# Two-layer transformer with mixed token mixers and product-key expert layers

A Trainium2 kernel in Tile, and a series of changes to it. Each change is traced through the code, then its result is given.

`build` traces two layers over `NT = 5` tiles of 128 tokens; each layer runs the mixers, a routing step and an expert layer. Routing picks 16 experts for each of 8 heads per token. For the `NL = 4` tiles, `clear_gates` zeroes the DRAM tensor `Gd` with DMAs from the Scalar queue, and `scatter_gates` then adds each gate into it by an indirect DMA from GpSimd, one DMA per column `k`. `a_chunk` computes expert activations, which a DMA stores to `gad`, and `v_phase` loads `gad[c]` and `Gd[c]`, multiplies them and accumulates matmuls in PSUM, while tile `PT` instead gathers expert rows with `gather_u` and `gather_v`. Tile derives the waits from the tracked accesses; the sixteen additions of one head, one per column, are placed in one no-dependency group.

## The inputs

The reference program's inputs, by name, type and shape:

~~~text
x_prompt: float32 [1, 128, 1024]
x_sample: float32 [1, 512, 1024]
c: float32 [1, 1024]
cache_win_k: float32 [1, 2, 128, 2, 64]
cache_win_v: float32 [1, 2, 128, 2, 64]
cache_diff_k: float32 [1, 2, 128, 4, 2, 32]
cache_diff_v: float32 [1, 2, 128, 4, 64]
c_ctx: float32 [1024]
w_mod: float32 [2, 1024, 6144]
b_mod: float32 [2, 6144]
w_in: float32 [2, 1024, 2048]
w_out: float32 [2, 1024, 1024]
chunk_w: float32 [2, 4, 128, 128]
chunk_b: float32 [2, 4, 128]
win_sink: float32 [2, 4]
diff_lam_q: float32 [2, 2, 32]
diff_lam_k: float32 [2, 2, 32]
diff_subln_g: float32 [2, 64]
pool_w: float32 [2, 4, 64, 64]
pool_scale: float32 [2, 256]
ln_g: float32 [2, 2, 1024]
ln_b: float32 [2, 2, 1024]
peer_wq: float32 [2, 1024, 1024]
peer_keys: float32 [2, 2, 128, 64]
peer_u: float32 [2, 16384, 1024]
peer_v: float32 [2, 16384, 1024]
~~~

## The kernel

This version passes the check below. Parts that the changes do not touch are left out, as marked.

~~~python
import math
import numpy as np
import concourse.bass as bass
from concourse import mybir
F32 = mybir.dt.float32
F32R = mybir.dt.float32r
BF16 = mybir.dt.bfloat16
I32 = mybir.dt.int32
U32 = mybir.dt.uint32
AF = mybir.ActivationFunctionType
OP = mybir.AluOpType
AX = mybir.AxisListType
PSUM = bass.MemoryType.PSUM
DRAM = bass.MemoryType.DRAM
D = 1024
DEPTH = 2
NT = 5
NL = 4
PT = 4
TOK = NT * 128
GRID_W = 64
POOL_SIZES = (2, 4, 8, 16)
ALPHA = (2 * DEPTH) ** 0.25
EPS = 1e-5
NEG = -1e30
LOWEST = -3.0e38
QK_B = 384
HPERM = (0, 2, 1, 3)
TAIL = 3
PTL = 0
WG = 2
XV = ()
PLAN = 'VVPVVVPVVPVVVVVV'
WMB = 12
KLAG = 2
XA = 3
NP = (0, 2)
KV = (4, 5, 6, 7)
NCH = 128
ORDER = (4, 0, 1, 2, 3)
LAG = 1
ASPLIT = 112
# ... lines 43 to 45 left out
DELAY = 12
LEAD = 48
MODN = 9
MID = 32
IDLE = 1
NS = 0
MD = (4, 5, 6, 7)
LOV = 0
POOLB = 4
XB = 7
XS = 2
WENG = 1
EB = 6
GV = 4
APOOL = 12
ETB = 2
VT = 2
RC = (0.7, 1, 1)
RB = (0, 1, 1)
RP = (0, 0.2, 0.2)
FILL = (3, 2, 2)
CS = 32 ** -0.5
def build(tc, nc, I, O, dbg=None):
    V, S, G, T = nc.vector, nc.scalar, nc.gpsimd, nc.tensor
    load = nc.sync.dma_start
    def mm(out, l, r, start, stop):
        return T.matmul(out, l, r, start=start, stop=stop, skip_group_check=True)
    def bcast_rows(src, n):
        return bass.AP(tensor=src.tensor, offset=src.offset, ap=[[0, 128], [1, n]])
    per = tc.alloc_tile_pool(name="per", bufs=1)
    strm = tc.alloc_tile_pool(name="strm", bufs=1)
    dram = tc.alloc_tile_pool(name="scratch", bufs=1, space=DRAM)
    ps_pool = tc.alloc_tile_pool(name="ps", bufs=1, space=PSUM)
# ... lines 79 to 81 left out
    def bank(pool, name):
        return pool.tile([128, 512], F32, name=name, bufs=2)
    def p1():
        return bank(ps_pool, "p1")
    def pacc():
        return bank(ps_pool, "pa")
    def sbank():
        turn[0] += 1
        return p1() if turn[0] % 2 else bank(extra[0], "sx")
    def p2():
        turn[0] += 1
        pool = extra[0] if PA[0] and turn[0] % 2 else ps_pool
        return pool.tile([128, 1024], F32, name="p2", bufs=1)
    def halves():
        ps = p2()
        return ps[:, :512], ps[:, 512:]
    def phase(name, wide):
        if extra[0]:
            extra[0].release()
        PA[0] = wide
        extra[0] = name and tc.alloc_tile_pool(name=name, bufs=1, space=PSUM, reuse_waits="tile")
    def raw_tile():
        return strm.tile([128, D], F32, name="raw", bufs=3)
    def hl_tile():
        return strm.tile([128, D], F32R, name="hl", bufs=10)
    cT = per.tile([128, 8, 2], F32, name="cT")
    load(cT, I["cT"])
    ident = per.tile([128, 128], F32, name="ident")
    nc.scalar.dma_start(ident, I["ident"])
    def x_tile(n, dt=F32):
        return per.tile([128, D], dt, name=f"x{n}", bufs=1)
    xs = [x_tile(n) for n in range(NT)]
    xd = [dram.tile([128, D], F32, name=f"xd{n}") for n in range(NT)]
    sT = per.tile([128, 8, 2], F32, name="sT")
    S.activation(sT, cT, AF.Silu)
    bmod = per.tile([128, DEPTH, 48], F32, name="bmod")
    load(bmod, I["bmod"])
    iota16 = per.tile([128, 16], F32, name="iota16")
    G.iota(iota16, pattern=[[1, 16]], base=0, channel_multiplier=0, allow_small_or_imprecise_dtypes=True)
    mhalf = per.tile([128, NT], F32, name="mhalf")
    G.memset(mhalf, -0.5)
    tokid = per.tile([128, NL], F32, name="tokid")
    G.iota(tokid, pattern=[[128, NL]], base=0, channel_multiplier=1, allow_small_or_imprecise_dtypes=True)
    masks = per.tile([128, 2, 128], BF16, name="masks")
    identb = per.tile([128, 128], BF16, name="identb")
    V.tensor_copy(identb, ident)
    Hhi = per.tile([128, 8, TOK], F32R, name="Hhi")
    Hlo = per.tile([128, 8, TOK], F32R, name="Hlo")
    lam = per.tile([128, DEPTH], F32, name="lam")
    nsink = per.tile([128, DEPTH, 4], F32, name="nsink")
    modT = [per.tile([128, 2, 48], F32, name=f"modT{l}") for l in range(DEPTH)]
    xsum = per.tile([128, NT, 2], F32, name="xsum")
    pscale = per.tile([128, DEPTH, 2], F32, name="pscale")
    chb = per.tile([128, DEPTH, 4], F32, name="chb")
    subg = per.tile([128, DEPTH, 64], F32, name="subg")
    def small_constants(sp):
# ... lines 138 to 143 left out
        mf = sp.tile([128, 2, 128], F32, name="mf")
        q(mf, I["masks"])
        V.tensor_copy(masks, mf)
        lq = sp.tile([128, DEPTH * 2, 32], F32, name="lq")
        lk = sp.tile([128, DEPTH * 2, 32], F32, name="lk")
# ... lines 149 to 151 left out
        ls = sp.tile([128, DEPTH, 2], F32, name="ls")
        V.tensor_reduce(ls, lq.rearrange("p (l j) d -> p l j d", j=2), axis=AX.X, op=OP.add)
        le = sp.tile([128, DEPTH, 2], F32, name="le")
        with tc.issue_after(pace[0].ins):
            S.activation(le, ls, AF.Exp)
        V.tensor_sub(lam, le[:, :, 1], le[:, :, 0])
# ... lines 158 to 161 left out
    def grp_of(n):
        return 1 if n < NL else 0
    def split(hi, lo, src, eng=None):
        S.activation(hi, src, AF.Copy)
        return (eng or V).tensor_sub(lo, src, hi.bitcast(F32))
    def sum_coefs(src, parts, jk):
        c = per.tile([128, 4], F32, name="cf", bufs=8)
        if len(parts) == 2:
            V.tensor_scalar(c[:, 0:1], parts[0], parts[1], -1.0 / D, op0=OP.add, op1=OP.mult)
        else:
            V.tensor_scalar(c[:, 0:1], parts[0], -1.0 / D, None, op0=OP.mult)
        S.activation(jk, src, AF.Square, bias=c[:, 0:1], accum_out=c[:, 1:2])
        G.tensor_scalar(c[:, 1:2], c[:, 1:2], 1.0 / D, EPS, op0=OP.mult, op1=OP.add)
        G.tensor_tensor(c[:, 1:2], c[:, 1:2], mhalf[:, 0:1], OP.pow)
        return c
    def first_norm(pool, n, l, part, pr):
        normalise(n, xs[n], part)
        modulate_T(n, l, 0, 8, xs[n], pr, xs[n])
    def normalise(n, xn, part):
        scale_shift(n, xn, hidden_coefs(n, part))
    def hidden_coefs(n, part):
        return sum_coefs(xs[n].rearrange("p (a b) -> p a b", a=8), [part], Hlo[:, :, n * 128:(n + 1) * 128])
    def scale_shift(n, xn, c):
        V.tensor_mul(c[:, 2:3], c[:, 0:1], c[:, 1:2])
        if NS:
            V.tensor_scalar(xn[:, :NS], xs[n][:, :NS], c[:, 0:1], c[:, 1:2], op0=OP.add, op1=OP.mult)
        S.activation(xn[:, NS:], xs[n][:, NS:], AF.Identity, bias=c[:, 2:3], scale=c[:, 1:2])
# ... lines 189 to 205 left out
    def modulate_T(n, *a):
        for _ in modulate_steps(n, *a):
            pass
    def load_pair(src, k, eng):
        raw = raw_tile()
        load(raw.rearrange("p (a b) -> p a b", a=2), src[:, 2 * k:2 * k + 2, :])
        wh, wl = hl_tile(), hl_tile()
        split(wh, wl, raw, eng or (G if k % 2 else V))
        return wh, wl
    def load_w(src, eng=None):
        return [load_pair(src, k, eng) for k in range(4)]
    def mm3_steps(ps, n, w):
        ts = slice(n * 128, (n + 1) * 128)
        for k in range(8):
            wh, wl = (t[:, (k % 2) * 512:(k % 2 + 1) * 512] for t in w[k // 2])
            mm(ps, Hhi[:, k, ts], wh, k == 0, False)
            yield
            mm(ps, Hhi[:, k, ts], wl, False, False)
            yield
            mm(ps, Hlo[:, k, ts], wh, False, k == 7)
            yield
    def mm3(ps, n, w):
        for _ in mm3_steps(ps, n, w):
            pass
    def load_mod(l, b, tile):
        w3 = tile.rearrange("p (a b) -> p a b", a=8)
        load(w3, I["wmod"][b])
        return w3
    def apply_mod(l, b0, ws, ps):
        n = len(ws)
        for i, w3 in enumerate(ws):
            for k in range(8):
                mm(ps[:, 2 * i:2 * i + 2], w3[:, k, :], sT[:, k, :], k == 0, k == 7)
        b1 = b0 + n
        finish_mod(l, b0, b1, ps[:, :2 * n].rearrange("p (b g) -> p g b", g=2))
    def mod_rows(P, ps=None):
        out = []
        for g in range(2):
            t = P.tile([128, D], F32, name="rowb", bufs=2)
# ... lines 245 to 251 left out
            else:
                nc.scalar.dma_start(t, bcast_rows(I["crow"][g], D))
                S.activation(t, t, AF.Silu)
            out.append(t)
        return out
    def mod_block(P, l, b, sB, bufs):
        w = P.tile([128, D], F32, name="wm", bufs=bufs)
        load(w, I["wmodT"][l, b])
        jk = P.tile([128, D], BF16, name="jk", bufs=1)
        dot_mod(w, l, b, sB, jk)
    def opening(P):
        win = I["win"][0]
        sB = mod_rows(P, lambda: bank(extra[0], "sx"))
        xT = P.tile([128, 8, TOK], F32, name="xT")
        acc = {}
        for i, n in enumerate(ORDER):
            acc[n] = pacc() if i < 2 else (p1() if i < 4 else p2()[:, :512])
        w = {}
# ... lines 270 to 287 left out
        def mod_in(b, how):
            if how == "P":
                apply_mod(0, b, [load_mod(0, b, P.tile([128, D], F32, name="wm", bufs=WMB))], bank(extra[0], "sx"))
            elif how == "V":
                mod_block(P, 0, b, sB, WMB)
            else:
                t = [P.tile([128, D], F32, name="wm", bufs=WMB) for _ in range(2)]
                load(t[1], I["wmodT"][0, b])
                for g in range(2):
                    G.tensor_mul(t[g], t[1], sB[g])
                    S.activation(t[g], t[g], AF.Copy, accum_out=modT[0][:, g, b:b + 1])
                finish_mod(0, b, b + 1, modT[0][:, :, b:b + 1])
        def hidden(k):
# ... lines 301 to 309 left out
            for n in ORDER:
# ... lines 311 to 313 left out
                mm(acc[n], Hlo[:, k, ts], wh, False, k == 7)
        with tc.manual_schedule(engines={mybir.EngineType.PE}):
            for n in ORDER[:XA]:
                tile_in(n)
# ... lines 318 to 330 left out
    def first_sum(n):
        S.activation(Hlo[:, :, n * 128:(n + 1) * 128], xs[n].rearrange("p (a b) -> p a b", a=8), AF.Copy,
                     accum_out=xsum[:, n, 1:2])
    def late_mods(P, o3):
        sB = []
        for g in range(2):
            t = o3[g].rearrange("p a b -> p (a b)")
            nc.scalar.dma_start(t, bcast_rows(I["crow"][g], D))
            S.activation(t, t, AF.Silu)
            sB.append(t)
        jk = o3[2][:, 0].bitcast(BF16)
        for b in range(16, MID):
            pt = P.tile([128, 2, 2], F32, name="mp", bufs=4)
            for i in range(2):
                c = slice(i * 512, (i + 1) * 512)
                w = P.tile([128, 640], F32, name="e", bufs=EB)[:, :512]
                load(w, I["wmodT"][0, b, :, c])
                for g in range(2):
                    if POOLB and b % POOLB == 0:
                        t = P.tile([128, 640], F32, name="e", bufs=EB)[:, :512] if g == 0 else w
# ... lines 351 to 358 left out
    def dot_mod(w, l, b, sB, jk):
        for g in range(2):
            V.scalar_tensor_tensor(jk, w, 1.0, sB[g], op0=OP.mult, op1=OP.mult,
                                   accum_out=modT[l][:, g, b:b + 1])
        finish_mod(l, b, b + 1, modT[l][:, :, b:b + 1])
    def mod_steps(P, blocks, bufs):
        sB = mod_rows(P)
        for l, b in blocks:
            mod_block(P, l, b, sB, bufs)
            yield
    def finish_mod(l, b0, b1, v):
        V.tensor_add(modT[l][:, :, b0:b1], v, bmod[:, l, None, b0:b1].to_broadcast([128, 2, b1 - b0]))
        for s in (8, 32):
            lo, hi = max(s, b0), min(s + 8, b1)
            if lo < hi:
                V.tensor_scalar(modT[l][:, :, lo:hi], modT[l][:, :, lo:hi], 1.0, None, op0=OP.add)
    def gate_row(r, l, g, c, ps):
        for k in range(8):
            T.transpose(ps[:, k * 128:(k + 1) * 128],
                        modT[l][:, g, c + k:c + k + 1].to_broadcast([128, 128]), ident)
        S.activation(r, ps, AF.Copy)
        return r
    def bc_row(r, src):
        load(r, bcast_rows(src, D))
        return r
    def post_norm(pool, n, parts, lg, lb, out):
        c = sum_coefs(xs[n], parts, pool.tile([128, D], BF16, name="jk", bufs=1))
        V.scalar_tensor_tensor(xs[n], xs[n], c[:, 0:1], lg, op0=OP.add, op1=OP.mult)
        V.scalar_tensor_tensor(xs[n], xs[n], c[:, 1:2], lb, op0=OP.mult, op1=OP.add, accum_out=out)
    def row512(P):
        return P.tile([128, 512], F32, name="proj", bufs=3)
    def mixers(l, P, acc, w):
# ... lines 391 to 394 left out
        for k, d in (("C", 32), ("B", 64)):
            tab[k] = P.tile([128, 2, NL, d], F32, name="rope" + k)
            load(tab[k], I["rope" + k])
        rC = [P.tile([128, 5 + s, 256], F32, name=f"rC{s}") for s in range(2)]
        kTB = P.tile([128, 5, 128], F32, name="kTB")
        kTBp = P.tile([128, 128], F32, name="kTBp")
        vBc = P.tile([128, 128], F32, name="vBc")
        vCc = P.tile([128, 4, 64], F32, name="vCc")
# ... lines 403 to 407 left out
        o3 = [P.tile([128, 4, 256], F32, name="o3", bufs=3) for _ in range(3)]
# ... lines 409 to 412 left out
        pw = P.tile([128, 2, 128], F32, name="pw")
# ... lines 414 to 417 left out
        oC = P.tile([128, NT, 4, 64], F32, name="oC")
        xr = [x_tile(n, F32R) for n in range(NT)]
        k3 = P.tile([128, 896], F32R, name="k3")
        qst = [xr[i // 2][:96, (i % 2) * 512:(i % 2 + 1) * 512] for i in range(4)]
        kst = [t[:96] for t in (xr[2], xr[3], xr[4], k3)]
        def tail_c(n, ps):
            if n == PT:
                for s in range(2):
                    S.activation(rC[s][:, 4 + s], ps[:, s * 256:(s + 1) * 256], AF.Copy)
                nc.scalar.dma_start(O["new_diff_k"][l], rC[1][:, 5])
            else:
                pc = row512(P)
                S.activation(pc, ps, AF.Copy)
                for s in range(2):
                    rope(P, rC[s][:, n + s], pc[:, s * 256:(s + 1) * 256], 256, 32, tab["C"][:, 0, n], tab["C"][:, 1, n])
        def tail_v(n, ps):
            vC[n] = P.tile([128, 4, 64], F32, name="vC", bufs=NT)
            dz[n] = P.tile([128, 256], F32, name="dz", bufs=7)
            S.activation(vC[n], ps[:, :256].rearrange("p (h d) -> p h d", h=4), AF.Copy)
            S.activation(dz[n], ps[:, 256:], AF.Copy)
            if n == PT:
                nc.scalar.dma_start(O["new_diff_v"][l].rearrange("p (h d) -> p h d", h=4), vC[n])
        def tail_b(n, ps):
            pb = row512(P)
            vB[n] = P.tile([128, 128], F32, name="vB", bufs=NT)
# ... lines 443 to 450 left out
            def late():
                pt = sbank()
                for b in range(3):
                    T.transpose(pt[:, b * 128:(b + 1) * 128], rq[:, b * 128:(b + 1) * 128], ident)
                qTB[n] = P.tile([128, 2, 128], F32, name="qTB", bufs=NT)
                S.activation(qTB[n], pt[:, :256].rearrange("p (a b) -> p a b", a=2), AF.Copy)
                S.activation(kTBp if n == PT else kTB[:, n, :], pt[:, 256:384], AF.Copy)
# ... lines 458 to 461 left out
            def late():
                pm = sbank()
                for h in range(4):
                    mm(pm[:, h * 64:(h + 1) * 64], cw[:, h, :], pa[:, 256 + h * 64:256 + (h + 1) * 64], h == 0, True)
                for h in range(4):
                    V.scalar_tensor_tensor(oA[n][:, h * 64:(h + 1) * 64], pm[:, h * 64:(h + 1) * 64],
                                           chb[:, l, h:h + 1], pa[:, h * 64:(h + 1) * 64],
                                           op0=OP.add, op1=OP.mult)
            return late
        def dense_steps(w, first):
            late = None
            for g, tail in list(enumerate((tail_c, tail_v, tail_b, tail_a)))[first:]:
                nw = []
                for n in ORDER:
                    pre = n == ORDER[-1] and g < 3
                    if pre:
                        nw.append(load_pair(win[g + 1], 0, WENG and V))
                    ps = pacc()
                    for i, _ in enumerate(mm3_steps(ps, n, w)):
                        if i == DELAY and late:
                            late()
                            late = None
                        if pre and i in (5, 11, 17):
                            nw.append(load_pair(win[g + 1], len(nw), WENG and V))
                        if i == 23:
                            late = tail(n, ps)
# ... lines 488 to 493 left out
        dense = dense_steps(w, 1 if acc else 0)
        mods = late_mods(P, o3) if l == 0 else iter(())
        done = [0]
        def fill(k):
            for _ in range(k):
                next(dense, None)
                done[0] += 1
                if done[0] % MODN == 0:
                    next(mods, None)
        if l:
            fill(NT * 24)
        env = dict(P=P, l=l, oB=oB, oC=oC, qTB=qTB, kTB=kTB, kTBp=kTBp, vB=vB, vBc=vBc, rC=rC,
                   vC=vC, vCc=vCc, qst=qst, kst=kst)
        B, Q, C = [b_stream(env)], [pool_stream(P, l, dz, oD, pw)], [c_stream(env)]
        def weave(streams, k, until):
            acc, d, go = [0.0] * len(streams), 0.0, True
            while go and not until():
                todo = []
                for i, (g, r) in enumerate(streams):
                    acc[i] += r
                    while acc[i] >= 1:
                        todo.append(g)
                        acc[i] -= 1
                go = not todo
# ... lines 518 to 523 left out
        never = lambda: False
        with tc.manual_schedule(engines={mybir.EngineType.PE}):
            fill(LEAD)
            weave([(C[0], RC[0])], FILL[0], lambda: len(vC) == NT)
# ... lines 528 to 543 left out
    def pool_stream(P, l, dz, oD, pw):
        for n in ORDER:
# ... lines 546 to 550 left out
            pd = sbank()
            for i, (m, s) in enumerate(slots):
                t = raw_tile()[:, :512].rearrange("p (a b) -> p a b", a=4)
                load(t, I["pmat"][s])
# ... lines 555 to 557 left out
            pT = P.tile([128, 256], F32, name="sq", bufs=1)
# ... lines 559 to 563 left out
            qT = P.tile([128, 256], F32, name="sq", bufs=1)
# ... lines 565 to 569 left out
            o = P.tile([128, 2, 128], F32, name="dz", bufs=7)
# ... lines 571 to 574 left out
    def thirds(eng, t, src, lo):
        hi = 0 if lo == 2 else 2
        eng.tensor_copy(t[:, :, 0], src)
        eng.tensor_copy(t[:, :, hi or 1], src)
        eng.tensor_sub(t[:, :, lo], src, t[:, :, 0].bitcast(F32))
        return t.bitcast(F32).rearrange("p a b c -> p a (b c)")
    def c_stack(v, h):
        P = v["P"]
        for j in range(2):
            q, k = v["qst"][h % 2 * 2 + j], v["kst"][h % 2 * 2 + j]
            rs = []
            for s in range(2):
                nb, c = 5 + s, h * 64 + j * 32
                r = P.tile([128, nb * 96], F32R, name=f"th{s}").rearrange("p (a b c) -> p a b c", a=nb, b=3)
                rs.append(thirds(G if h or j >= VT else V, r, v["rC"][s][:, :, c:c + 32], 1 if s else 2))
            for _ in range(IDLE):
                yield
# ... lines 592 to 600 left out
    def c_score(v, n, h, st, j):
        P = v["P"]
        q, k = v["qst"][h % 2 * 2 + j], v["kst"][h % 2 * 2 + j]
        t = P.tile([128, 640], F32, name="e", bufs=EB)
        if j == 0:
            st.update(e=[], sm=P.tile([128, 2], F32, name="smc", bufs=4))
        st["e"].append(t)
        mx = P.tile([128, 2], F32, name="mxc", bufs=4)
        if n == PT:
# ... lines 610 to 621 left out
        if j == 1:
            W = 128 if n == PT else 640
            c = P.tile([128, 4], F32, name="cc", bufs=4)
# ... lines 625 to 630 left out
    def c_turn(v, n, h, st):
        P, nk, e = v["P"], st["nk"], st["e"][0]
        eT = st["eT"] = P.tile([128, 640], F32, name="eT", bufs=ETB)
        ps = sbank()
        m = min(nk, 4)
        for b in range(m):
            T.transpose(ps[:, b * 128:(b + 1) * 128], e[:, b * 128:(b + 1) * 128], ident)
        S.activation(eT[:, :m * 128], ps[:, :m * 128], AF.Copy)
        if nk == 5:
            ps = sbank()
            T.transpose(ps[:, :128], e[:, 512:640], ident)
            V.tensor_copy(eT[:, 512:640], ps[:, :128])
    def c_values(v, n, h, st):
# ... lines 644 to 650 left out
        if h == 3:
            sq = P.tile([128, 256], F32, name="sq", bufs=1).rearrange("p (h d) -> p h d", h=4)
            G.tensor_mul(sq, oc, oc)
            ms = P.tile([128, 4], F32, name="ms", bufs=2)
# ... lines 655 to 705 left out
    def b_scores(v, n, kv, st, blk):
# ... lines 707 to 712 left out
        W = nk * 128
# ... lines 714 to 726 left out
        if blk == 0:
            st.update(lo=lo, nk=nk, W=W, e=[], sm=P.tile([128, 2, 2], F32, name="sm", bufs=4),
                      nm=P.tile([128, 2], F32, name="nm", bufs=4))
# ... lines 730 to 732 left out
        mx = P.tile([128, 1], F32, name="mx", bufs=4)
        V.reduce_max(mx, ps[:, :W], axis=AX.X)
        V.scalar_tensor_tensor(nm[:, b1], mx, -0.125, ns, op0=OP.mult, op1=OP.min)
        t = P.tile([128, 640], F32, name="e", bufs=EB)
        S.activation(t[:, :W], ps[:, :W], AF.Exp, bias=nm[:, b1], scale=0.125, accum_out=sm[:, 0, b1])
        st["e"].append(t)
        if blk == 1:
            V.tensor_sub(sm[:, 1], nm, nsink[:, l, 2 * kv:2 * kv + 2])
# ... lines 741 to 743 left out
    def b_turn(v, n, kv, st, blk):
        P, W = v["P"], st["W"]
        pt = sbank()
        for b in range(st["nk"]):
            T.transpose(pt[:, b * 128:(b + 1) * 128], st["e"][blk][:, b * 128:(b + 1) * 128], ident)
        eT = P.tile([128, 640], F32, name="eT", bufs=ETB)
        if blk:
            V.tensor_copy(eT[:, :W], pt[:, :W])
        else:
            S.activation(eT[:, :W], pt[:, :W], AF.Copy)
        st[blk] = eT
    def b_values(v, n, kv, st, blk):
        eT = st[blk]
        pt = sbank()
        nk = st["nk"]
        for b in range(nk):
            if n == PT:
                vv = v["vB"][PT]
            else:
                vv = v["vB"][st["lo"] + b] if b < nk - 1 else v["vBc"]
            mm(pt[:, :64], eT[:, b * 128:(b + 1) * 128], vv[:, kv * 64:kv * 64 + 64], b == 0, b == nk - 1)
        h = 2 * kv + blk
        V.tensor_scalar(v["oB"][n][:, h * 64:(h + 1) * 64], pt[:, :64], st["sm"][:, 0, blk:blk + 1], None, op0=OP.mult)
# ... lines 767 to 778 left out
    def out_and_route(l, P, hn, sv, si, clear):
        if dbg and "oT" in dbg:
            load(dbg["oT"][l], Hhi.bitcast(F32))
        rows = [P.tile([128, D], F32, name=f"row{i}") for i in range(4)]
# ... lines 783 to 785 left out
        part = P.tile([128, NT, 3], F32, name="part")
        def norm2(n):
            post_norm(P, n, [part[:, n, 0:1], part[:, n, 1:2]], lg, lb, part[:, n, 2:3])
            k4 = [P.tile([128, D], F32, name="k4", bufs=3) for _ in range(2)]
            normalise(n, k4[0], part[:, n, 2:3])
            modulate_T(n, l, 24, 32, k4[0], (p1(), p1()), k4[1])
            hf_ = k4[1].rearrange("p (a b) -> p a b", a=8)
            if n == PT:
                ps = p2()
                for k in range(8):
                    T.transpose(ps[:, k * 128:(k + 1) * 128], hf_[:, k, :], ident)
                S.activation(hn, ps, AF.Copy)
        def route_mods():
            sB = []
            for g in range(2):
                t = P.tile([128, D], F32, name="k4", bufs=3)
                nc.scalar.dma_start(t, bcast_rows(I["crow"][g], D))
                S.activation(t, t, AF.Silu)
                sB.append(t)
            for b in range(MID, 40):
                t = P.tile([128, 4, 2, 128], F32, name="sc", bufs=3).rearrange("p a b c -> p (a b c)")
                load(t, I["wmodT"][0, b])
                dot_mod(t, 0, b, sB, P.tile([128, D], BF16, name="jk", bufs=1))
                yield
        mods = route_mods() if l == 0 else iter(())
        for hf in range(2):
            w = load_w(I["wout"][l, hf])
# ... lines 813 to 817 left out
            for i, n in enumerate(ORDER):
# ... lines 819 to 822 left out
                t = P.tile([128, 512], F32, name="gtmp", bufs=2)
# ... lines 824 to 826 left out
                for _ in range(0 if hf else (NT - 1 + 40 - MID) // NT):
                    next(mods, None)
                if hf and i >= LAG:
                    norm2(ORDER[i - LAG])
# ... lines 831 to 836 left out
        kd = P.tile([128, 256], F32, name="kd")
# ... lines 838 to 840 left out
        for hf in range(2):
            w = load_w(I["wq"][l, hf], G)
            for n in ORDER:
                ps = pacc()
                mm3(ps, n, w)
                q = P.tile([128, 512], F32, name="gtmp", bufs=2)
# ... lines 847 to 850 left out
                qT = P.tile([128, 512], F32, name="qT", bufs=2)
# ... lines 852 to 855 left out
                sc = P.tile([128, 4, 2, 128], F32, name="sc", bufs=3)
                S.activation(sc.rearrange("p a b c -> p (a b c)"), pk, AF.Copy)
                for b in range(4):
                    for j in range(2):
                        top16(sc[:, b, j, :], sv[n][:, hf * 4 + b, j, :], si[n][:, hf * 4 + b, j, :])
    def top16(s, v, i):
        V.max(v[:, 0:8], s)
        V.max_index(i[:, 0:8], v[:, 0:8], s)
        V.match_replace(s, v[:, 0:8], s, LOWEST)
        V.max(v[:, 8:16], s)
        V.max_index(i[:, 8:16], v[:, 8:16], s)
    def pick(P, n, sv, si, i1, i2, gt):
        sif = P.tile([128, 8, 2, 16], F32, name="sif", bufs=1)
        V.tensor_copy(sif, si)
        cv = P.tile([128, 8, 16], F32, name="cv", bufs=1)
        ci = P.tile([128, 8, 16], U32, name="ci", bufs=1)
        cand = P.tile([128, 8, 16, 16], F32, name="cand", bufs=1)
        G.tensor_tensor(cand, sv[:, :, 0, :, None].to_broadcast([128, 8, 16, 16]),
                        sv[:, :, 1, None, :].to_broadcast([128, 8, 16, 16]), OP.add)
        for h in range(8):
            top16(cand[:, h].rearrange("p a b -> p (a b)"), cv[:, h, :], ci[:, h, :])
            yield
        ab = P.tile([128, 2, 8, 16], U32, name="ab", bufs=1)
        V.tensor_single_scalar(ab[:, 0], ci, 4, OP.logical_shift_right)
        V.tensor_single_scalar(ab[:, 1], ci, 15, OP.bitwise_and)
        abf = P.tile([128, 2, 8, 16], F32, name="abf", bufs=1)
        V.tensor_copy(abf, ab)
        for j, dst in ((0, i1), (1, i2)):
            eq = P.tile([128, 8, 16, 16], F32, name="eq", bufs=1)
            V.tensor_tensor(eq, abf[:, j, :, :, None].to_broadcast([128, 8, 16, 16]),
                            iota16[:, None, None, :].to_broadcast([128, 8, 16, 16]), OP.is_equal)
            G.tensor_tensor(eq, eq, sif[:, :, j, None, :].to_broadcast([128, 8, 16, 16]), OP.mult)
            V.tensor_reduce(dst.rearrange("p (h k) -> p h k", h=8), eq, axis=AX.X, op=OP.add)
            yield
        g3 = gt.rearrange("p (h k) -> p h k", h=8)
        V.tensor_sub(g3, cv, cv[:, :, 0:1].to_broadcast([128, 8, 16]))
        S.activation(gt, gt, AF.Exp)
        z = P.tile([128, 8], F32, name="z", bufs=2)
        V.reduce_sum(z, g3, axis=AX.X)
        V.reciprocal(z, z)
        V.tensor_mul(g3, g3, z[:, :, None].to_broadcast([128, 8, 16]))
    def clear_gates(P, Gd):
        z = P.tile([128, D], F32, name="gth", bufs=2)[:, :512]
        G.memset(z, 0.0)
        z = z[:, None, :].to_broadcast([128, 4, 512])
        for c in range(0, NCH, 4):
            nc.scalar.dma_start(Gd[c:c + 4].rearrange("c p t -> p c t"), z)
            yield
    def scatter_gates(P, l, n, Gd, i1, i2, gt):
        off = P.tile([128, 128], F32, name="off", bufs=2)
        io = P.tile([128, 128], I32, name="io", bufs=2)
        V.scalar_tensor_tensor(off, i2, 128.0, i1, op0=OP.mult, op1=OP.add)
        V.tensor_scalar(off, off, 512.0, tokid[:, n:n + 1], op0=OP.mult, op1=OP.add)
        V.tensor_copy(io, off)
        flat = Gd.rearrange("c p (t o) -> (c p t) o", o=1)
        for k in range(128):
            d = G.indirect_dma_start(out=flat, out_offset=bass.IndirectOffsetOnAxis(ap=io[:, k:k + 1], axis=0),
                                     in_=gt[:, k:k + 1], in_offset=None, compute_op=OP.add)
            tc.add_to_no_dep_group(f"gate{l}_{n}_{k // 16}", d.ins)
            if k % 4 == 3:
                yield
    def a_chunk(Q, l, c):
        raw = raw_tile()
        load(raw, I["uT"][l, c])
        uh, ul = hl_tile(), hl_tile()
        on_pool = c < APOOL
        sub = split(uh, ul, raw, G if on_pool else V)
        if on_pool:
            pace[0] = sub
        ps = pacc()
        for k in range(8):
            ks = slice(k * 128, (k + 1) * 128)
            mm(ps, uh[:, ks], Hhi[:, k, 0:512], k == 0, False)
            mm(ps, uh[:, ks], Hlo[:, k, 0:512], False, False)
            mm(ps, ul[:, ks], Hhi[:, k, 0:512], False, k == 7)
        ga = Q.tile([128, 512], F32, name="ga", bufs=2)
        S.activation(ga, ps, AF.Gelu_apprx_tanh)
        return ga
    def gather_u(P, l, idx, hn, dots):
        for k in range(128):
            t = P.tile([128, D], F32, name="gth", bufs=2)
            G.indirect_dma_start(out=t, out_offset=None, in_=I["u"],
                                 in_offset=bass.IndirectOffsetOnAxis(ap=idx[:, k:k + 1], axis=0))
            V.scalar_tensor_tensor(t, t, 1.0, hn, op0=OP.mult, op1=OP.mult, accum_out=dots[:, k:k + 1])
            yield
    def gather_v(P, l, idx, gt, dots, accp):
        bufs = GV
        S.activation(dots, dots, AF.Gelu_apprx_tanh)
        V.tensor_mul(dots, dots, gt)
        for k in range(128):
            t = P.tile([128, D], F32, name="gth", bufs=bufs)
            G.indirect_dma_start(out=t, out_offset=None, in_=I["v"],
                                 in_offset=bass.IndirectOffsetOnAxis(ap=idx[:, k:k + 1], axis=0))
            if k == 0:
                V.tensor_scalar(accp, t, dots[:, 0:1], None, op0=OP.mult)
            else:
                V.scalar_tensor_tensor(accp, t, dots[:, k:k + 1], accp, op0=OP.mult, op1=OP.add)
            yield
    def v_phase(l, P, pv, Gd, gad, steps, mods, finish):
        ws = {}
        def prep(c):
            ga = P.tile([128, 512], F32, name="gr", bufs=4)
            load(ga, gad[c])
            gt = P.tile([128, 512], F32, name="gate", bufs=6)
            load(gt, Gd[c])
            V.tensor_mul(ga, ga, gt)
            w = P.tile([128, 2, 512], F32R, name="whl", bufs=4)
            split(w[:, 0], w[:, 1], ga)
            raw = raw_tile()
            load(raw, I["vC"][l, :, c, :])
            vh, vl = hl_tile(), hl_tile()
            split(vh, vl, raw, V)
            ws[c] = (w, vh, vl)
            if True:
                next(steps, None)
                if c % 16 == 15:
                    next(steps, None)
                if c >= MOD0 and (c - MOD0) % 2 == 0:
                    next(mods, None)
        def use(c, n):
            w, vh, vl = ws[c]
            ns = slice(n * 128, (n + 1) * 128)
            p0, q0 = pv[n]
            a, z = c == 0, c == NCH - 1
            h0, h1 = slice(0, 512), slice(512, 1024)
            mm(p0, w[:, 0, ns], vh[:, h0], a, False)
            mm(q0, w[:, 0, ns], vh[:, h1], a, False)
            mm(p0, w[:, 0, ns], vl[:, h0], False, False)
            mm(q0, w[:, 0, ns], vl[:, h1], False, False)
            mm(p0, w[:, 1, ns], vh[:, h0], False, z)
            mm(q0, w[:, 1, ns], vh[:, h1], False, z)
        for c in range(NCH - TAIL):
            prep(c)
            for n in range(NL):
                use(c, n)
        for c in range(NCH - TAIL, NCH):
            prep(c)
        finish(-1)
        E = mybir.EngineType
        with tc.manual_schedule(engines={E.PE, E.DVE, E.Activation, E.Pool}):
            for i in range(NL + 2):
                for n in {0: (0,), 1: (1,), 2: (2, 3)}.get(i, ()):
                    for c in range(NCH - TAIL, NCH):
                        use(c, n)
                finish(i)
    def close_layer(l, P, n, f, g2, lg, lb):
        t = P.tile([128, D], F32, name="wm", bufs=2)
# ... lines 1003 to 1010 left out
        c = sum_coefs(xs[n], [xsum[:, n, 0:1]], P.tile([128, D], BF16, name="jk", bufs=1))
# ... lines 1012 to 1021 left out
        scale_shift(n, xs[n], c)
        yield
        yield from modulate_steps(n, l + 1, 0, 8, xs[n], (pacc(), pacc()) if n == PT else (p1(), p1()), xs[n])
    for l in range(DEPTH):
        phase(f"psM{l}", 0)
        if l == 0:
            with tc.tile_pool(name="setup", bufs=1) as sp:
                acc, w = opening(sp)
                small_constants(sp)
        with tc.tile_pool(name=f"m{l}", bufs=1) as P:
            mixers(l, P, *((None, None) if l else (acc, w)))
        phase(f"psA{l}", 1)
        with tc.tile_pool(name=f"q{l}", bufs=1) as Q:
            accp = Q.tile([128, D], F32, name="accp")
            A = tc.alloc_tile_pool(name=f"a{l}", bufs=1)
            hn = A.tile([128, D], F32, name="hn")
            gp = Q.tile([128, 128], F32, name="gp")
            idx = Q.tile([128, 128], I32, name="idx")
            dots = Q.tile([128, 128], F32, name="dots")
            rows = [Q.tile([128, D], F32, name=f"g2row{i}") for i in range(2)]
            Gd = dram.tile([NCH, 128, 512], F32, name=f"Gd{l}")
            gad = [dram.tile([128, 512], F32, name=f"gad{l}_{c}") for c in range(NCH)]
            with tc.tile_pool(name=f"t{l}", bufs=1) as TP:
                i1, i2, gt, sv, si = {}, {}, {}, {}, {}
                for n in range(NT):
                    sv[n] = TP.tile([128, 8, 2, 16], F32, name="sv", bufs=NT)
                    si[n] = TP.tile([128, 8, 2, 16], U32, name="si", bufs=NT)
                with tc.tile_pool(name=f"r{l}", bufs=1) as R:
                    out_and_route(l, R, hn, sv, si, clear_gates(A, Gd))
                with tc.tile_pool(name=f"tt{l}", bufs=1) as R:
                    def start_pick(n):
                        i1[n] = R.tile([128, 128], F32, name="i1", bufs=2)
                        i2[n] = R.tile([128, 128], F32, name="i2", bufs=2)
                        gt[n] = R.tile([128, 128], F32, name="gt", bufs=2) if n < NL else gp
                        return pick(R, n, sv[n], si[n], i1[n], i2[n], gt[n])
                    def show(n):
                        if dbg and "i1" in dbg:
                            load(dbg["i1"][l, n], i1[n])
                            load(dbg["i2"][l, n], i2[n])
                            load(dbg["gt"][l, n], gt[n])
                    def gates():
                        for n in range(NL):
                            nxt = start_pick(n + 1) if n < NL - 1 else iter(())
                            for i, _ in enumerate(scatter_gates(R, l, n, Gd, i1[n], i2[n], gt[n])):
                                if i % 2:
                                    next(nxt, None)
                                yield
                            for _ in nxt:
                                pass
                            show(n)
                    for n in (PT, 0):
                        for _ in start_pick(n):
                            pass
                        if n == PT:
                            idf = R.tile([128, 128], F32, name="sif", bufs=1)
                            V.scalar_tensor_tensor(idf, i1[n], 128.0, i2[n], op0=OP.mult, op1=OP.add)
                            V.tensor_scalar(idf, idf, float(l * 16384), None, op0=OP.add)
                            V.tensor_copy(idx, idf)
                            show(n)
                    steps = gather_u(A, l, idx, hn, dots)
                    bg = gates()
                    for c in range(ASPLIT):
                        nc.scalar.dma_start(gad[c], a_chunk(A, l, c))
                        if c < APOOL:
                            with tc.issue_after(pace[0].ins):
                                next(steps, None)
                        else:
                            next(steps, None)
                        if c >= T0:
                            for _ in range((c + 1 - T0) * 128 // (T1 - T0) - (c - T0) * 128 // (T1 - T0)):
# ... lines 1092 to 1094 left out
            with tc.tile_pool(name=f"ta{l}", bufs=1) as R:
                mods = mod_steps(R, [(0, b) for b in range(40, 48)], 4) if l == 0 else iter(())
                for c in range(ASPLIT, NCH):
                    nc.scalar.dma_start(gad[c], a_chunk(A, l, c))
                    next(steps, None)
                    next(mods, None)
                for g in range(2):
                    gate_row(rows[g], l, g, 40, p2())
            A.release()
            with tc.tile_pool(name=f"v{l}", bufs=1) as R:
                phase(f"psV{l}", 1)
                wide = [p2(), p2()]
                pv = [(pacc(), pacc()), (p1(), p1())] + [(t[:, :512], t[:, 512:]) for t in wide]
                if dbg and "f" in dbg:
                    load(dbg["f"][l, PT], accp)
                jobs, lgb = {}, []
                def step(n):
                    if n == PT and n not in jobs:
                        lgb.extend(bc_row(R.tile([128, D], F32, name="rowb", bufs=2), I[k][l, 1]) for k in ("ln_g", "ln_b"))
                    if n not in jobs:
                        f = (accp,) if n == PT else (pv[n] if n < 2 else (wide[n - 2],))
                        jobs[n] = close_layer(l, R, n, f, rows[grp_of(n)], *lgb)
                    next(jobs[n], None)
                def finish(i):
                    if i < 0:
                        for _ in range(5):
                            step(PT)
                        return
                    tile = lambda k: PT if k == -1 else (k if 0 <= k < NL else None)
                    for k in (i - 2, i, i - 1, i, i - 2, i, i - 1, i - 2):
                        if tile(k) is not None and (k >= 0 or i > 0):
                            step(tile(k))
                v_phase(l, R, pv, Gd, gad, gather_v(R, l, idx, gp, dots, accp),
                        mod_steps(R, [(1, b) for b in range(48)], 2) if l == 0 else iter(()), finish)
    phase(None, 0)
    ps_pool.release()
    dram.release()
    strm.release()
    per.release()
def rope_tables(dim):
    rows = 512 // GRID_W
    row = np.repeat(np.arange(rows, dtype=np.float32), GRID_W)
    col = np.tile(np.arange(GRID_W, dtype=np.float32), rows)
    nf = dim // 4
    inv = (np.float32(10000.0) ** (-np.arange(nf, dtype=np.float32) / np.float32(nf))).astype(np.float32)
    ar, ac = row[:, None] * inv, col[:, None] * inv
    ang = np.concatenate([ar, ar, ac, ac], axis=-1).astype(np.float32)
    sign = np.repeat(np.array([-1, 1, -1, 1], np.float32), nf)
    fold = lambda a: np.ascontiguousarray(a.astype(np.float32).reshape(NL, 128, dim).transpose(1, 0, 2))
    return fold(np.cos(ang)), fold(np.sin(ang) * sign)
def pool_tables():
    def full(s):
        m = np.zeros((4, s, s), np.float64)
        t = np.arange(s)
        for g, w in enumerate(POOL_SIZES):
            lo, hi = np.clip(t - w // 2, 0, s), np.clip(t + w // 2, 0, s)
            for i in range(s):
                m[g, lo[i]:hi[i], i] = 1.0 / (hi[i] - lo[i])
            m[g, t, t] -= 1.0
        return m
    f, p = full(512), full(128)
    out = np.zeros((6, 128, 4, 128), np.float64)
    b = lambda i, j: f[:, i * 128:(i + 1) * 128, j * 128:(j + 1) * 128].transpose(1, 0, 2)
    for s, m in enumerate((b(0, 0), b(1, 1), b(3, 3), b(0, 1), b(2, 1), p.transpose(1, 0, 2))):
        out[s] = m
    return out.astype(np.float32)
def layout(x):
    x = {k: np.asarray(v) for k, v in x.items()}
    L = DEPTH
# ... lines 1164 to 1201 left out
OUTS = [("y_p", (128, D)), ("y_s", (512, D)), ("new_win_k", (DEPTH, 128, 128)), ("new_win_v", (DEPTH, 128, 128)),
        ("new_diff_k", (DEPTH, 128, 256)), ("new_diff_v", (DEPTH, 128, 256))]
SHAPES = [(1, 128, D), (1, 512, D), (1, DEPTH, 128, 2, 64), (1, DEPTH, 128, 2, 64), (1, DEPTH, 128, 4, 2, 32),
          (1, DEPTH, 128, 4, 64)]
def kernel(**inputs):
    import concourse.bacc as _bacc
    import concourse.tile as _tile
    from concourse.bass_utils import run_bass_kernel_spmd as _run
    nc = _bacc.Bacc("TRN2", target_bir_lowering=False, num_devices=1)
    arrays = layout(inputs)
    I = {k: nc.dram_tensor(k, a.shape, mybir.dt.from_np(a.dtype), kind="ExternalInput").ap()
         for k, a in arrays.items()}
    O = {k: nc.dram_tensor(k, s, F32, kind="ExternalOutput").ap() for k, s in OUTS}
# ... lines 1215 to 1220 left out
~~~

## The check

Each version is built for the chip and then run in the instruction-level simulator with its race detector on. The run must end, and the outputs must be finite and agree with the reference within bounds. A version can fail by a data race (a PSUM bank conflict among them), a semaphore race, a deadlock, NaN or inf, wrong values, a read of memory that it has not written, or a refusal by the build. The simulator fills memory that was never written with NaN and refuses most reads of bytes that still belong to an earlier tile. Tile gives a tile its slot at its first write; tiles of one tag take their slots in the order in which the code first writes them, while other ready work may be reordered; a deadlock over slots is found when the kernel is built.

## Change 1, to the kernel above

~~~diff
--- before.py
+++ after.py
@@ -12,6 +12,7 @@
 AX = mybir.AxisListType
 PSUM = bass.MemoryType.PSUM
 DRAM = bass.MemoryType.DRAM
+AFTER = mybir.DependencyInfo(mybir.DependencyClass.Sync, mybir.DependencyReason.DATA)
 D = 1024
 DEPTH = 2
 NT = 5
@@ -100,6 +101,9 @@
             extra[0].release()
         PA[0] = wide
         extra[0] = name and tc.alloc_tile_pool(name=name, bufs=1, space=PSUM, reuse_waits="tile")
+    def behind(later, earlier):
+        for e in earlier:
+            tc.add_manual_dep(later.ins, e.name, AFTER, reason="additions to the gates in order")
     def raw_tile():
         return strm.tile([128, D], F32, name="raw", bufs=3)
     def hl_tile():
@@ -894,24 +898,31 @@
         V.reduce_sum(z, g3, axis=AX.X)
         V.reciprocal(z, z)
         V.tensor_mul(g3, g3, z[:, :, None].to_broadcast([128, 8, 16]))
-    def clear_gates(P, Gd):
+    def clear_gates(P, Gd, done):
         z = P.tile([128, D], F32, name="gth", bufs=2)[:, :512]
         G.memset(z, 0.0)
         z = z[:, None, :].to_broadcast([128, 4, 512])
         for c in range(0, NCH, 4):
-            nc.scalar.dma_start(Gd[c:c + 4].rearrange("c p t -> p c t"), z)
-            yield
-    def scatter_gates(P, l, n, Gd, i1, i2, gt):
+            done.append(nc.scalar.dma_start(Gd[c:c + 4].rearrange("c p t -> p c t"), z).ins)
+            yield
+    def scatter_gates(P, l, n, Gd, i1, i2, gt, done):
         off = P.tile([128, 128], F32, name="off", bufs=2)
         io = P.tile([128, 128], I32, name="io", bufs=2)
         V.scalar_tensor_tensor(off, i2, 128.0, i1, op0=OP.mult, op1=OP.add)
         V.tensor_scalar(off, off, 512.0, tokid[:, n:n + 1], op0=OP.mult, op1=OP.add)
         V.tensor_copy(io, off)
+        now = []
         flat = Gd.rearrange("c p (t o) -> (c p t) o", o=1)
         for k in range(128):
             d = G.indirect_dma_start(out=flat, out_offset=bass.IndirectOffsetOnAxis(ap=io[:, k:k + 1], axis=0),
                                      in_=gt[:, k:k + 1], in_offset=None, compute_op=OP.add)
-            tc.add_to_no_dep_group(f"gate{l}_{n}_{k // 16}", d.ins)
+            key = f"gate{l}_{n}_{k // 16}"
+            tc.add_to_no_dep_group(key, d.ins)
+            tc.declare_no_dep(d.ins, group=key, reason="the 16 experts of one head are distinct")
+            behind(d, done)
+            now.append(d.ins)
+            if k % 16 == 15:
+                done[:], now = now, []
             if k % 4 == 3:
                 yield
     def a_chunk(Q, l, c):
@@ -951,13 +962,13 @@
             else:
                 V.scalar_tensor_tensor(accp, t, dots[:, k:k + 1], accp, op0=OP.mult, op1=OP.add)
             yield
-    def v_phase(l, P, pv, Gd, gad, steps, mods, finish):
+    def v_phase(l, P, pv, Gd, gad, done, steps, mods, finish):
         ws = {}
         def prep(c):
             ga = P.tile([128, 512], F32, name="gr", bufs=4)
             load(ga, gad[c])
             gt = P.tile([128, 512], F32, name="gate", bufs=6)
-            load(gt, Gd[c])
+            behind(load(gt, Gd[c]), done)
             V.tensor_mul(ga, ga, gt)
             w = P.tile([128, 2, 512], F32R, name="whl", bufs=4)
             split(w[:, 0], w[:, 1], ga)
@@ -1040,6 +1051,7 @@
             dots = Q.tile([128, 128], F32, name="dots")
             rows = [Q.tile([128, D], F32, name=f"g2row{i}") for i in range(2)]
             Gd = dram.tile([NCH, 128, 512], F32, name=f"Gd{l}")
+            done = []
             gad = [dram.tile([128, 512], F32, name=f"gad{l}_{c}") for c in range(NCH)]
             with tc.tile_pool(name=f"t{l}", bufs=1) as TP:
                 i1, i2, gt, sv, si = {}, {}, {}, {}, {}
@@ -1047,7 +1059,7 @@
                     sv[n] = TP.tile([128, 8, 2, 16], F32, name="sv", bufs=NT)
                     si[n] = TP.tile([128, 8, 2, 16], U32, name="si", bufs=NT)
                 with tc.tile_pool(name=f"r{l}", bufs=1) as R:
-                    out_and_route(l, R, hn, sv, si, clear_gates(A, Gd))
+                    out_and_route(l, R, hn, sv, si, clear_gates(A, Gd, done))
                 with tc.tile_pool(name=f"tt{l}", bufs=1) as R:
                     def start_pick(n):
                         i1[n] = R.tile([128, 128], F32, name="i1", bufs=2)
@@ -1062,7 +1074,7 @@
                     def gates():
                         for n in range(NL):
                             nxt = start_pick(n + 1) if n < NL - 1 else iter(())
-                            for i, _ in enumerate(scatter_gates(R, l, n, Gd, i1[n], i2[n], gt[n])):
+                            for i, _ in enumerate(scatter_gates(R, l, n, Gd, i1[n], i2[n], gt[n], done)):
                                 if i % 2:
                                     next(nxt, None)
                                 yield
@@ -1124,7 +1136,7 @@
                     for k in (i - 2, i, i - 1, i, i - 2, i, i - 1, i - 2):
                         if tile(k) is not None and (k >= 0 or i > 0):
                             step(tile(k))
-                v_phase(l, R, pv, Gd, gad, gather_v(R, l, idx, gp, dots, accp),
+                v_phase(l, R, pv, Gd, gad, done, gather_v(R, l, idx, gp, dots, accp),
                         mod_steps(R, [(1, b) for b in range(48)], 2) if l == 0 else iter(()), finish)
     phase(None, 0)
     ps_pool.release()
~~~

The change records the `clear_gates` stores and each head's sixteen gate additions in `done`, adds explicit dependencies on it, and calls `declare_no_dep` within each head. Two things are to be checked: whether every addition still waits for the `clear_gates` stores, earlier heads' additions and its writers of `io` and `gt`, and whether `done` holds the last head's sixteen additions when `v_phase` loads `Gd[c]`.

`clear_gates` appends each store to `done`, and its generator goes only to `out_and_route`, which returns before `gates()` starts. `declare_no_dep` removes Tile's ordering among the additions on `Gd`; `io` and `gt` are other tiles, so the tracked edges from `V.tensor_copy(io, off)` and from `pick` remain. For `Gd`, `behind(d, done)` supplies `Sync` edges, that is, waits for full completion. The first head's columns 0 to 15 wait for the clears. At `k % 16 == 15` the in-place `done[:], now = now, []` leaves those sixteen additions, and each of the next sixteen waits for all of them. The chain links 4 × 8 = 32 heads, because 128 is a multiple of 16 and `done` outlives each call. Every edge points to an earlier instruction, so no circle forms.

The pacing expression, which the change leaves as it was, telescopes to 128 between `T0` and `T1`, and `gates()` yields 4 × 32 = 128 times. The update at `k = 127` stands before that column's `yield`. `behind(load(gt, Gd[c]), done)` therefore ties each of the 128 loads to the last sixteen additions, which were issued only after all earlier heads had landed.

Verdict: it passes the check.

Result: the version passed the check.

## Change 2, on top of change 1

~~~diff
--- before.py
+++ after.py
@@ -916,13 +916,7 @@
         for k in range(128):
             d = G.indirect_dma_start(out=flat, out_offset=bass.IndirectOffsetOnAxis(ap=io[:, k:k + 1], axis=0),
                                      in_=gt[:, k:k + 1], in_offset=None, compute_op=OP.add)
-            key = f"gate{l}_{n}_{k // 16}"
-            tc.add_to_no_dep_group(key, d.ins)
-            tc.declare_no_dep(d.ins, group=key, reason="the 16 experts of one head are distinct")
-            behind(d, done)
-            now.append(d.ins)
-            if k % 16 == 15:
-                done[:], now = now, []
+            tc.add_to_no_dep_group(f"gate{l}_{n}_{k // 16}", d.ins)
             if k % 4 == 3:
                 yield
     def a_chunk(Q, l, c):
~~~

The change removes `declare_no_dep`, the `behind` call and the updates of `done` from `scatter_gates`, leaving only `add_to_no_dep_group` on each gate addition. Two things are to be checked: whether additions of different heads to `Gd` stay ordered after the clears and one another, and whether each `load(gt, Gd[c])` in `v_phase` waits for every addition while `done` lists only the `clear_gates` stores.

The `clear_gates` stores write slices of `Gd`, and each addition names `flat`, a rearranged view of the whole of `Gd`, as its output. Tile tracks both through the access history of that tensor. `add_to_no_dep_group` puts an addition only in the group of its own key, and `gate{l}_{n}_{k // 16}` gives 4 × 8 = 32 keys of sixteen columns in a layer. The clears are in no group, and columns 15 and 16 carry different keys. With `declare_no_dep` removed, the edges from clear to addition and from head to head stay. Inside a key, the sixteen columns are distinct candidates of one head, so they need no order.

`load(gt, Gd[c])` belongs to no group either. It reads a slice of the tensor that all 512 additions name as output, so Tile makes it wait for the members of the last group, and earlier groups precede those. The waits are on completion, and the DMA page of the Trainium skill states that the full increment means all data has landed. `done` still holds the clears, so `behind` only repeats edges to stores that the additions already follow.

Verdict: it passes the check.

Result: the version passed the check.

## Change 3, to the kernel above

~~~diff
--- before.py
+++ after.py
@@ -911,7 +911,9 @@
         for k in range(128):
             d = G.indirect_dma_start(out=flat, out_offset=bass.IndirectOffsetOnAxis(ap=io[:, k:k + 1], axis=0),
                                      in_=gt[:, k:k + 1], in_offset=None, compute_op=OP.add)
-            tc.add_to_no_dep_group(f"gate{l}_{n}_{k // 16}", d.ins)
+            key = f"gate{l}_{n}_{k // 16}"
+            tc.add_to_no_dep_group(key, d.ins)
+            tc.declare_no_dep(d.ins, group=key, reason="the 16 experts of one head are distinct")
             if k % 4 == 3:
                 yield
     def a_chunk(Q, l, c):
~~~

The change keeps each gate addition in its no-dependency group and also calls `declare_no_dep` on it with the same key. Two things are to be checked: whether each addition to `Gd` stays ordered against the `clear_gates` stores, other heads' additions and the `v_phase` loads, and whether the sixteen additions of one group address distinct elements of `Gd` through `io`.

Each addition has `compute_op=OP.add`, so its DMA reads elements of `Gd` and writes them back later. The index built in `off` is `(i2 * 128 + i1) * 512` plus the token number, which contains no head. Two heads of one token that choose the same expert therefore address the same element. `declare_no_dep` takes the additions of one key out of Tile's ordering against one another on `Gd`, a column past the first of a key can lose with that its order behind earlier keys as well, and the code adds no explicit edge. Column 17, in head 1, can then be issued behind column 15 with no wait for it.

Issue order on GpSimd's queue does not help. The Trainium skill's DMA page says that a later descriptor can read before an earlier one has written, and that a write which lands between an accumulate's read and its write is lost.

The second place holds: the sixteen columns of one group are distinct candidates of one head. That covers nothing across groups, so an addition reads `Gd` unsynchronised with an earlier head's write, before `v_phase` loads anything.

Verdict: it fails with a data race.

Result: the version failed with a data race.

~~~text
RaceCondition: Single-core race (core 0)
READ(Gd0_3124) without proper synchronization with prior op WRITE(Gd0_3124) that updates DMASW6_49 to 704, but this READ only waited on DMASW6_49 >= 688. Both are SDMA packets (numbered per (queue, engine) ring, over the whole run, in the order their producers registered them): prior is packet #350 on SWDGE queue 0 (qPoolDynamic) engine 8; current is packet #353 on SWDGE queue 0 (qPoolDynamic) engine 8: same ring (engine 8), but no packet from #350 up to (not including) #353 carries DMB, and a bit on the later packet itself orders nothing before it. Remedy: DMB on the earlier packet (or one be [cut]
[cut]
~~~
